# A change to a kernel

A Trainium2 kernel in raw Bass. Each change is traced through the code before it is run; then its result is given, and at the end why.

## The inputs

From the reference program:

~~~python
D_MODEL = 1024
BATCH = 1
SEQ = 512
DEPTH = 1
EPS = 1e-6
A_GROUPS = 8
A_GROUP_DIM = D_MODEL // A_GROUPS
A_WIDTH = A_GROUPS * A_GROUP_DIM
CHUNK = 128
B_HEADS = 8
B_HEAD_DIM = D_MODEL // 16
B_V_DIM = 2 * B_HEAD_DIM
QK_WIDTH = B_HEADS * 2 * B_HEAD_DIM
B_WIDTH = B_HEADS * B_V_DIM
Q_BLOCK = 128
IN_COLS = 2 * A_WIDTH + 2 * QK_WIDTH + B_WIDTH
N_GROUPS = 4
EXPERTS_PER_GROUP = 8
N_EXPERTS = N_GROUPS * EXPERTS_PER_GROUP
TOP_K = 2
D_EXPERT = D_MODEL // 4
MOE_BLOCK = 128
MEM_LEN = 256
HEAD_DIM = 64
NSA_HEADS = 8
NSA_GROUPS = 2
NSA_HPG = NSA_HEADS // NSA_GROUPS
NSA_WIDTH = NSA_HEADS * HEAD_DIM
KV_WIDTH = NSA_GROUPS * HEAD_DIM
CMP_BLOCK = 32
CMP_STRIDE = 16
CMP_HIDDEN = 256
SLC_BLOCK = 64
SLC_TOPK = 16
WINDOW = 512
NSA_Q_BLOCK = 64
FORCE = 1e6
CONV_WIDTH = 512
CONV_KSIZE = 31
MEM_HEADS = 4
MEM_HEAD_DIM = 128
MEM_WIDTH = MEM_HEADS * MEM_HEAD_DIM
N_BRANCH = 3
D_FF = -(-8 * D_MODEL // (3 * 256)) * 256
RMS_EPS = 1e-6
LN_EPS = 1e-5
def setup_inputs(seed=0):
    out = dict(first_inputs(seed))
    for name, value in second_inputs(seed + 1).items():
        if name != "x":
            out[name + "_2"] = value
    return out
def setup_inputs(seed=0):
    import zlib
    import numpy as np
    out = dict(_drawn_inputs(seed))
    spreads = {}
    factors = {'v_norm_g': 3.743,
     'b_s': 2.961,
     'q_norm_g': 4.238,
     'k_norm_g': 2.86,
     'lambda_k1': 5.195,
     'lambda_q2': 5.584,
     'sub_norm_g': 3.944,
     'b_gate': 3.786,
     'b_rg': 5.837,
     'b_re': 4.757,
     'norm_mix_2': 8.0,
     'nsa_qk_norm_2': 8.0,
     'cmp_pos_2': 46.296,
     'conv_b_2': 47.61,
     'conv_ln_g_2': 40.009,
     'conv_ln_b_2': 198.599,
     'norm_mem_2': 8.0,
     'mem_qk_norm_2': 8.0,
     'norm_ffn_2': 14.405}
    for name, (base, spread) in spreads.items():
        noise = np.random.default_rng([zlib.crc32(name.encode()), seed]).standard_normal(out[name].shape)
        drawn = base * np.exp(spread * noise) if base else spread * noise
        out[name] = __import__('jax').numpy.asarray(drawn.astype(out[name].dtype))
    for name, factor in factors.items():
        out[name] = (out[name] * factor).astype(out[name].dtype)
    return out
~~~

## The kernel

This version passes the check below. Parts that the changes do not touch are left out, as marked.

~~~python
from contextlib import ExitStack
import numpy as np
import concourse.bass as bass
from concourse import mybir
ALU = mybir.AluOpType
ACT = mybir.ActivationFunctionType
F32 = mybir.dt.float32
AX = mybir.AxisListType.X
P = 128
D = 1024
T = 512
KD = D // P
NT = T // P
HEADS1 = 8
EXPERTS, GROUPS, EPG, DFE = 32, 4, 8, 256
# ... lines 16 to 30 left out
RS = 4
R32 = mybir.dt.float32r
CPE = 3 * FE
PAIRS = EPG // 2
SLOTS = 64
# ... lines 36 to 47 left out
MOE0, MOE1 = C0["moe"], C0["moe"] + EXPERTS * CPE
CMP0, CMP1 = C0["cmp"], C0["cmp"] + 8
# ... lines 50 to 55 left out
def split_no(c):
    return c if c < MOE0 else c - (MOE1 - MOE0) - (CMP1 - CMP0 if c >= CMP1 else 0)
# ... lines 58 to 90 left out
def block_program(nc, xT, memT, stream, small, rows, outT, cT_dram, x_dram, gates_dram, tok_dram):
    with ExitStack() as ctx:
# ... lines 93 to 96 left out
        psum = ctx.enter_context(nc.psum_tensor("psum", [P, 8, 512], F32))
        area_at = -(-nc.sbuf_base // 32) * 32
# ... lines 99 to 103 left out
        high_at = -(-nc.sbuf_base // 32) * 32
# ... lines 105 to 136 left out
        weights_used = sem("weights_used")
# ... lines 138 to 141 left out
        def tile(i, n=512):
            return area[:, i, 0:n]
# ... lines 144 to 151 left out
        X = 0
        VA = K
        HF, HG, CBT = 48, 8, 24
        SQ1, XG, XT, LS = 48, 32, 16, 56
        HH, HL, Q2, QM, KSW, KM, VM, VSW, UP, CV, ON = 8, 16, 24, 28, 32, 34, 36, 38, 40, 4, 0
# ... lines 157 to 162 left out
        def rounded(name, first, shape):
            return nc.alloc_sbuf_tensor_at(name, shape, R32, offset=area_at + 2048 * first)
        xt = area[:, XT:XT + 8, :].rearrange("p (t a) b -> p t (a b)", t=NT)
        rows_in = area[:, 24:32, :].rearrange("p (q a) b -> p q (a b)", q=PAIRS)
# ... lines 167 to 176 stand in the diff
        rsl = [area[:, 58, 8 + PAIRS * x:8 + PAIRS * x + PAIRS] for x in range(2)]
        WCOL = EPG + 2
        cbx = row[:, 384:384 + NT * GROUPS * WCOL].rearrange("p (i g n) -> p i g n", i=NT, g=GROUPS)
        idx = nc.alloc_sbuf_tensor_at("idx", [P, 2 * PAIRS], mybir.dt.uint32, offset=area_at + 2048 * 58 + 64)
        posm = row[:, 0:160].rearrange("p (i e) -> p i e", i=NT)
        slot = row[:, 160:224]
        before = row[:, 256:384]
        flag = sb("flag", [1, 8])
        flag_i = ctx.enter_context(nc.sbuf_tensor("flag_i", [1, 8], mybir.dt.int32))
        st = {}
        for part in ("sq", "sum", "root", "out"):
            st["norm" + part] = sem(f"norm_{part}")
# ... lines 189 to 194 left out
        S = lambda name: st[name]
        HB = {"qk": 0, "kv": 16, "q2": 18, "km": 26}
        NB = {"n1": 0, "nx": 1, "nm": 2, "nf": 3}
# ... lines 198 to 313 left out
        def _(pool):
# ... lines 315 to 350 left out
            def split(lo, hi):
                turns = (hi - lo) // 12
                with pool.Fori(0, turns) as t:
                    for j in range(12):
                        low(t * 12 + (split_no(lo) + j + 1), lo + j)
                for c in range(lo + 12 * turns, hi):
                    low(split_no(c) + 1, c)
            def low(count, c):
                pool.wait_ge(w_hi, count)
                for n in (slice(0, 512), slice(512, CH)):
                    ins = nc.gpsimd.tensor_tensor(ring_lo[:, c % RS, n], ring[:, c % R, n],
                                                  ring_hi[:, c % RS, n].bitcast(F32), ALU.subtract)
                ins.then_inc(w_lo, 1)
# ... lines 364 to 370 left out
            for n in range(2 * KD):
                c = C0["gate1"] + RS + n
                low(split_no(c) + 1, c)
                if n % 2:
# ... lines 375 to 377 left out
                    nc.gpsimd.tensor_tensor(tr(YAL + k), tile(U + k), tr(YAH + k).bitcast(F32), ALU.subtract).then_inc(
# ... lines 379 to 386 left out
            nc.gpsimd.iota(slot, pattern=[[1, SLOTS]], base=1, channel_multiplier=0,
                           allow_small_or_imprecise_dtypes=True).then_inc(S("consts2"), 1)
            pool.wait_ge(S("consts2"), 1)
            nc.gpsimd.memset(before, 1.0).then_inc(S("consts2"), 1)
            pool.wait_ge(S("consts2"), 2)
            nc.gpsimd.affine_select(out=before, in_=before, compare_op=ALU.is_gt, fill=0.0, base=0,
                                    pattern=[[1, P]], channel_multiplier=-1).then_inc(S("consts2"), 1)
            nc.gpsimd.iota(cbx[:, :, :, EPG + 1], pattern=[[P, NT], [0, GROUPS]], base=0, channel_multiplier=1,
                           allow_small_or_imprecise_dtypes=True).then_inc(S("consts2"), 1)
# ... lines 396 to 407 left out
            crowded = pool.value_load(flag_i[0:1, 0:1], min_val=0, max_val=1)
            with pool.If(crowded == 1):
# ... lines 410 to 412 left out
                with pool.Fori(0, GROUPS) as g:
                    pool.wait_ge(S("fb_hid"), g * (EPG * FE) + 1)
                    for e in range(EPG):
                        pool.dma_start(tile(CBT + e), cT_dram[bass.ds(g * EPG + e, 1), :].partition_broadcast(
                            P).rearrange("p a n -> p (a n)")).then_inc(S("cb_in"), 16)
# ... lines 418 to 424 stand in the diff
                tap, c = divmod(s, 2)
                c += 2
                src, w = upad[:, c, tap:tap + T], par("convw", c * TAPS + tap)
                if tap == 0:
                    ins = nc.gpsimd.tensor_scalar(tile(CV + c), src, w, par("convb", c), ALU.mult, ALU.add)
                else:
                    term = tile(KVC + s % 2)
                    pool.wait_ge(S("conv_pool"), s - 1)
                    link(nc.gpsimd.tensor_scalar(term, src, w, 0.0, ALU.mult, ALU.add))
                    ins = nc.gpsimd.tensor_tensor(tile(CV + c), tile(CV + c), term, ALU.add)
                ins.then_inc(S("conv_pool"), 1)
            for n in range(3 * KD):
                for s in range(3 * n, min(3 * n + 3, 2 * TAPS)):
                    conv_step(s)
                c = C0["gate2"] + RS + n
                low(split_no(c) + 1, c)
            split(C0["merge2"] + RS, NCHUNK)
        @block.tensor
        def _(pe):
            def wait_chunk(c):
                pe.wait_ge(w_lo, split_no(c) + 1)
            def mm(out, lhsT, rhs, first, last):
                return nc.tensor.matmul(out, lhsT, rhs, start=first, stop=last)
# ... lines 448 to 453 left out
            def by_tile(c, bank, rhs, n=T, off=0, nk=KD, used=True):
# ... lines 455 to 457 left out
                if used:
                    ins.then_inc(weights_used, 1)
                return ins
            def token_sums(sq, k, last):
                for t in range(NT):
                    ins = mm(psum[:, t, 0:1], sq[:, P * t:P * t + P], ones[:, 0:1], k == 0, last)
                return ins
            def spread_rstd(count, bank=7):
                if count == 1:
                    pe.wait_ge(consts, 16)
                wide(4, 6)
                pe.wait_ge(S("rstd_ok"), count)
                for t in range(NT):
                    ins = mm(psum[:, bank, P * t:P * t + P], root[:, 1, t:t + 1].to_broadcast([P, P]), ident[:], True,
                             True)
                ins.then_inc(S("rstd_bc"), 1)
                wide(3, 6)
# ... lines 475 to 477 left out
            def norm_sum(name, sq, n=T, bank=7):
                for k in range(KD):
                    pe.wait_ge(S("normsq"), KD * NB[name] + k + 1)
                    ins = mm(psum[:, bank, 0:n], ones[:], sq(k), k == 0, k == KD - 1)
                ins.then_inc(S("normsum"), 1)
            def token_major(c, banks, lhs, nt, ready):
                for kp in range(4):
# ... lines 485 to 492 left out
                    ins.then_inc(weights_used, 1)
# ... lines 494 to 661 left out
            for m in range(2):
                k = KD - 1
                mm3(psum[:, m, :], parts(C0["out1"] + m, P * k, P * k + P), (tr(MGH + k), tr(MGL + k)), False,
                    True).then_inc(weights_used, 1)
# ... lines 666 to 690 left out
            pe.wait_ge(S("sq_sum"), KD - 2)
# ... lines 692 to 696 left out
            pe.wait_ge(S("consts2"), 4)
# ... lines 698 to 712 left out
            def turn_sel(g, p, bank):
                for i in range(NT):
                    ins = nc.tensor.transpose(psum[:, bank, P * i:P * i + P],
                                              sel[:, i, P * p:P * p + P].bitcast(F32), ident[:])
                ins.then_inc(S("sp_t"), 1)
            def weigh(g, p, bank, at, first=0):
                for i in range(NT):
                    ins = mm(psum[:, bank, at + first:at + WCOL], sel[:, i, P * p:P * p + P].bitcast(F32),
                             cbx[:, i, g, first:WCOL], i == 0, i == NT - 1)
                return ins
# ... lines 723 to 728 stand in the diff
                    return arrived(c, 0)
                def turn_rows(g, p, half):
                    pe.wait_ge(S(f"rows_in{p}"), 16 * (g + 1))
                    if p == 0 and g >= 2:
                        pe.wait_ge(S("sp_x"), 16 * (g - 1) - 1 + half)
# ... lines 734 to 740 left out
                def scatter(g, half, m):
                    if m == 0:
                        pe.wait_ge(S("sp_yl"), PAIRS * g + 2 * half + 2)
                        pe.wait_ge(S("sp_selT"), PAIRS * (g + 1))
                    if half == 0 and m < 2 and g < GROUPS - 1:
                        pe.wait_ge(S("sp_gd" if m else "sp_ga"), PAIRS * (g + 2))
                    elif g or half or m >= 2:
                        pe.wait_ge(S("sp_x"), KD * (2 * g + half) + m - 1)
                    for p in (2 * half, 2 * half + 1):
                        for x, t in enumerate((yt_hi, yt_lo)):
                            ins = mm(psum[:, 5 + m % 2, :], t[:, p, P * m:P * m + P], selT[g % 2][:, p, :],
                                     p % 2 == 0 and x == 0, p % 2 == 1 and x == 1)
                    ins.then_inc(S("sp_s"), 1)
# ... lines 754 to 784 left out
                def unit(g, n):
                    more = g < GROUPS - 1
                    if g == 0 and n < 12:
                        opening(n)
                    elif n < 4:
                        if n == 0 and more:
                            pe.wait_ge(S("sp_sel"), PAIRS * (g + 2))
                            pe.wait_ge(S("sp_selT"), PAIRS * (g + 1))
                            for p in range(PAIRS):
                                ins = weigh(g + 1, p, 7, WCOL * p)
                            ins.then_inc(S("sp_c"), 1)
                        if g:
                            scatter(g - 1, 1, 2 * n)
                            scatter(g - 1, 1, 2 * n + 1)
                    elif n < 8:
                        if more:
                            if n == 4:
                                pe.wait_ge(S("sp_cs"), 2 * (g + 2))
                            else:
                                pe.wait_ge(S("sp_selT"), PAIRS * (g + 1) + n - 4)
                            turn_sel(g + 1, n - 4, 7)
                    elif n < 12:
                        if more:
                            turn_rows(g + 1, n - 8, 0)
                            turn_rows(g + 1, n - 8, 1)
                    elif n < 16:
                        scatter(g, 0, 2 * n - 24)
                        scatter(g, 0, 2 * n - 23)
                def between(g, p, step):
                    if p == 0 and step in (1, 4, 7):
                        unit(g, step // 3)
                    elif p and step in (1, 4, 7, 10):
                        unit(g, 4 * p - 1 + step // 3)
                def first(g, p, kps):
                    for kp in kps:
                        w = [chunk(g, GC["h", p] + 2 * kp + ex) for ex in range(2)]
                        for k in (2 * kp, 2 * kp + 1):
                            if k == 0 or k == 4:
                                pe.wait_ge(S("sp_gd" if k else "sp_ga"), PAIRS * g + p + 1)
                            for ex in range(2):
                                s0 = P * p + SLOTS * ex
                                ins = mm(psum[SLOTS * ex:SLOTS * ex + SLOTS, p % 2, :],
                                         tile(HGS[g % 2] + k)[:, s0:s0 + SLOTS],
                                         w[ex][:, 512 * (k % 2):512 * (k % 2) + 512], k == 0, k == KD - 1)
                                if k == 2 * kp + 1:
                                    ins.then_inc(weights_used, 1)
                            between(g, p, k)
                def turn(g, p):
                    pe.wait_ge(S("sp_hid"), g * PAIRS + p + 1)
                    for f in range(FE):
                        ins = nc.tensor.transpose(psum[:, 2, P * f:P * f + P],
                                                  root[:, 0, 256 * (p % 2) + P * f:256 * (p % 2) + P * f + P],
# ... lines 837 to 853 stand in the diff
                            if p < PAIRS - 1:
                                between(g, p + 1, 8 + 2 * f + half)
# ... lines 856 to 858 left out
                for g in range(GROUPS):
                    first(g, 0, range(4))
                    for p in range(1, PAIRS):
                        first(g, p, (0, 1))
# ... lines 863 to 873 stand in the diff
                pe.wait_ge(S("rt_out"), 2)
                mm(psum[:, 5, :], ones[:], tile(SQ1), True, False)
# ... lines 876 to 881 left out
                with pe.Fori(0, GROUPS) as g:
                    for step, p in SEQ:
                        if step == "h":
                            pe.wait_ge(S("fb_hid"), g * (EPG * FE) + (2 * FE * p + 1))
                            pe.wait_ge(S("fb_add"), g * (PAIRS * KD) + (KD * max(p - 1, 0) + 1))
                            for kp in range(4):
                                for ex in range(2):
# ... lines 889 to 896 left out
                                    ins.then_inc(weights_used, 1)
                        else:
                            pe.wait_ge(S("fb_hid"), g * (EPG * FE) + (2 * FE * min(p + 2, PAIRS) + 1))
                            w2s = {}
                            for m in range(KD):
                                pe.wait_ge(S("fb_add"), g * (PAIRS * KD) + max(KD * p + m - 4 + 2, 1))
                                for x in range(4):
# ... lines 904 to 908 left out
                                             tile(HG + 4 * (p % 2) + FE * ex + f), x == 0, x == 3)
                                    if m == KD - 1:
# ... lines 911 to 916 stand in the diff
                    pe.wait_ge(loads[(MOE0 + i) % R], 16 * landed(c) + turns)
                    return ring[:, (MOE0 + i) % R, :]
                x, half = divmod(i - R, 2)
                pe.wait_ge(S(f"more{x}"), 16 * ((c - MOE0) // RM + 1) + turns)
# ... lines 921 to 935 stand in the diff
                for t in range(NT):
                    for kk in range(4):
                        k = 4 * kp + kk
                        if t == 0:
                            pe.wait_ge(S("normout"), KD * NB["nx"] + k + 1)
                        ins = mm3(psum[:, t, 0:256], tokens(HH, HL)(k, t), parts(c, 256 * kk, 256 * kk + 256),
                                  k == 0, k == KD - 1)
                ins.then_inc(weights_used, 1)
# ... lines 944 to 962 left out
            for kv in range(2):
                pe.wait_ge(S("kv_xp"), 4 * kv + 4)
                for q in range(4):
# ... lines 966 to 973 left out
                    ins.then_inc(weights_used, 1)
# ... lines 975 to 987 left out
            pe.wait_ge(S("normroot"), NB["nm"] + 1)
            normed("q2", q2_entries())
            pe.wait_ge(S("normout"), KD * NB["nm"] + 8)
            normed("km", km_entries(), prior=lambda j: pe.wait_ge(S("hdout"), HB["q2"] + 5 + j))
            for kp in range(4):
# ... lines 993 to 999 left out
                ins.then_inc(weights_used, 1)
            pe.wait_ge(S("hdout"), HB["km"] + 4)
            pe.wait_ge(S("vm_out"), 2)
            def gate2(n, ks):
# ... lines 1004 to 1010 left out
                if KD - 1 in ks:
                    ins.then_inc(weights_used, 1)
# ... lines 1013 to 1134 left out
            token_sums(tile(SCR2), 0, True).then_inc(S("normsum"), 1)
# ... lines 1136 to 1171 left out
        def _(act):
            def A(out, in_, f, bias=0.0, scale=1.0, accum=None):
                if accum is not None:
                    return nc.scalar.activation(out, in_, f, bias=bias, scale=scale, accum_out=accum)
                return nc.scalar.activation(out, in_, f, bias=bias, scale=scale)
            used = [0]
            def high(c):
                act.wait_ge(loads[c % R], 16 * landed(c))
                A(ring_hi[:, c % RS, :], ring[:, c % R, :], ACT.Copy).then_inc(w_hi, 1)
# ... lines 1181 to 1187 left out
            def norm(name, src, sq, n=T, ready=None, bank=7, then=None):
                for k in range(KD):
                    if ready is not None:
                        ready(k)
                    A(sq(k), src(k), ACT.Square).then_inc(S("normsq"), 1)
                if then is not None:
                    then()
                act.wait_ge(S("normsum"), NB[name] + 1)
                if n == T and name != "n2":
                    A(root[:, 1, 0:NT], psum[:, 0:NT, 0], ACT.Sqrt, bias=eps[:, 0:1], scale=1.0 / D).then_inc(
                        S("normroot"), 1)
                    return
                A(root[:, 0, 0:n], psum[:, bank, 0:n], ACT.Sqrt, bias=eps[:, 0:1], scale=1.0 / D).then_inc(
                    S("normroot"), 1)
# ... lines 1202 to 1271 left out
            for hf in range(2):
                follow(C0["vb"] + 4 * hf + 4)
                for t in range(NT):
                    A(vb[:, t, 512 * hf:512 * hf + 512], psum[:, 4 * hf + t, :], ACT.Copy).then_inc(S("v_out"), 1)
# ... lines 1276 to 1278 left out
            def gate1(u):
                if u % 2 == 0 and 2 <= u <= 4 * KD:
                    n = u // 2 - 1
                    act.wait_ge(weights_used, C0["gate1"] + n + 1)
                    if n >= 2:
                        act.wait_ge(S(f"gate_kept{n % 2}"), 16 * (n // 2))
                    A(tile(STAGE1 + n % 2), psum[:, 7, :], ACT.Copy).then_inc(S("gate_raw"), 1)
# ... lines 1286 to 1302 left out
            A(root[0:8, 0, :], psum[0:8, 6, :], ACT.Sqrt, eps[0:8, 0:1], 1.0 / P).then_inc(S("onroot"), 1)
            act.wait_ge(S("gates_in0"), 16 * 2 * KD)
            for j in range(2):
                for m in range(KD):
# ... lines 1307 to 1309 left out
                    if j and m:
                        act.wait_ge(S("merged"), m)
                        act.dma_start(tile(X + m - 1), xT[m - 1]).then_inc(x_in, 16)
            act.wait_ge(S("merged"), KD)
            act.dma_start(tile(X + KD - 1), xT[KD - 1]).then_inc(x_in, 16)
# ... lines 1315 to 1317 left out
            def preload(f, at):
                A(flag[0:1, at:at + 1], eps[0:1, 0:1], f)
            def x1_rows(m):
                act.wait_ge(S("xt_t"), m + 1)
                A(xt[:, :, P * m:P * m + P], psum[:, 4 + m % 2, :].rearrange("p (t n) -> p t n", t=NT),
                  ACT.Copy).then_inc(S("xt_out"), 1)
# ... lines 1324 to 1328 left out
            for m in range(KD - 1):
                after_out1(m)
                A(tile(SQ1 + m), tile(X + m), ACT.Square).then_inc(S("x1_sq"), 1)
                A(tile(XG + m), tile(X + m), ACT.Copy, 0.0, par("norm2", m)).then_inc(S("xg"), 1)
# ... lines 1333 to 1336 left out
            A(tile(SQ1 + KD - 1), tile(X + KD - 1), ACT.Square).then_inc(S("x1_sq"), 1)
            x1_rows(KD - 2)
            act.wait_ge(S("lg_mm"), 1)
            A(rs[:, 8, :], psum[:, 7, 256:260], ACT.Sqrt, eps[:, 0:1], 1.0 / D).then_inc(S("rt_root"), 1)
            x1_rows(KD - 1)
            preload(ACT.Exp, 3)
            act.wait_ge(S("rt_max"), 1)
            A(rt[:, 1, :, 0:GROUPS], rt[:, 1, :, 0:GROUPS], ACT.Exp).then_inc(S("rt_exp"), 1)
            act.wait_ge(S("rt_max"), 2)
            A(rs[:, 5, :], rs[:, 4, :], ACT.Exp).then_inc(S("rt_exp"), 1)
            preload(ACT.Silu, 4)
            def turned_sel(g, p, bank):
                act.wait_ge(S("sp_t"), g * PAIRS + p + 1)
                A(selT[g % 2][:, p, :], psum[:, bank, :], ACT.Copy).then_inc(S("sp_selT"), 1)
            def gathered():
                def rows_even(g, p):
                    act.wait_ge(S("sp_g"), 2 * (g * PAIRS + p) + 1)
                    A(area[:, HGS[g % 2]:HGS[g % 2] + 4, P * p:P * p + P],
                      psum[:, 5, :].rearrange("p (k n) -> p k n", k=4), ACT.Copy).then_inc(S("sp_ga"), 1)
                def silu(g, p):
                    act.wait_ge(weights_used, g * CPG + (C0["moe"] + GC["h", p] + 8))
                    if p == 0:
                        act.wait_ge(S("sp_cs"), 2 * (g + 1))
                    if p >= 2:
# ... lines 1361 to 1367 stand in the diff
                for p in range(PAIRS):
                    rows_even(0, p)
                silu(0, 0)
                for p in range(PAIRS):
# ... lines 1372 to 1390 stand in the diff
                    if more:
                        turned_sel(g + 1, 0, 7)
                    silu(g, 1)
# ... lines 1394 to 1400 stand in the diff
                    silu(g, 2)
# ... lines 1402 to 1413 stand in the diff
                with act.Fori(0, GROUPS) as g:
                    for n in range(EPG):
                        for f in range(FE):
# ... lines 1417 to 1422 stand in the diff
                dense()
# ... lines 1424 to 1433 stand in the diff
            follow(C0["vsw"] + 2)
            for t in range(NT):
                A(vsw[:, t, :], psum[:, t, 0:256], ACT.Copy).then_inc(S("vsw_out"), 1)
# ... lines 1437 to 1441 left out
            for j in range(2):
                follow(C0["kv2"] + 3 + j)
                A(tile(KVC + j), psum[:, 2 + j, :], ACT.Copy).then_inc(S("kv_raw"), 1)
            act.wait_ge(S("kv_raw"), 2)
            for j in range(2):
                src = tile(KVC + j).rearrange("p (n two) -> p two n", two=2)
                for g in range(2):
                    for par_ in range(2):
                        A(x2[64 * par_:64 * par_ + 64, j, g, :], src[64 * g:64 * g + 64, par_, :], ACT.Copy).then_inc(
# ... lines 1451 to 1462 left out
            for g in range(2):
                if g == 0:
                    A(vc[0:NCMP, :, :], psum[0:NCMP, 5, 0:128].rearrange("p (g n) -> p g n", g=2), ACT.Copy).then_inc(
                        S("cmp_out"), 1)
            act.wait_ge(S("cmp_mm"), 2)
            A(root[0:64, 0, 0:2 * NCMP], psum[0:64, 6, 0:2 * NCMP], ACT.Sqrt, eps[0:64, 0:1], 1.0 / 64).then_inc(
                S("cmp_root"), 1)
            act.wait_ge(S("cmp_out"), 4)
            norm("nm", lambda k: mem_tiles[:, k, :], lambda k: mem_sq[:, k, :], MEM,
                 ready=lambda k: act.wait_ge(mem_in, 16 * KD) if k == 0 else None, bank=0)
            act.wait_ge(S("normout"), KD * NB["nm"] + 8)
# ... lines 1474 to 1477 left out
            for t in range(2):
                A(tile(VM + t), psum[:, 6 + t, :], ACT.Copy).then_inc(S("vm_out"), 1)
            act.wait_ge(S("hdsum"), HB["km"] + 4)
            def gate2_out(n):
                act.wait_ge(weights_used, C0["gate2"] + n + 1)
                if n >= 2:
                    act.wait_ge(S(f"gate_kept{n % 2}"), 16 * (KD + n // 2))
                A(root[:, n % 2, :], psum[:, 7, :], ACT.Copy).then_inc(S("gate_raw"), 1)
# ... lines 1486 to 1489 left out
            def nsa_turned(u, x):
# ... lines 1491 to 1494 left out
                if x < 4:
                    A(tile(PT2 + x, n), psum[:, 4 + x % 2, 0:n], ACT.Copy).then_inc(S("npt"), 1)
                else:
                    A(nsa_cpt(x - 4), psum[0:NCMP, 4 + x % 2, 0:P], ACT.Copy).then_inc(S("npt"), 1)
# ... lines 1499 to 1581 left out
        def _(dve):
# ... lines 1583 to 1590 left out
            def split(hi, lo, raw):
                link(V.tensor_copy(hi, raw))
                return V.tensor_tensor(lo, raw, hi.bitcast(F32), ALU.subtract)
            def norm(name, src, raw, hi, lo, gain, n=T, bc=0):
                dve.wait_ge(S("normroot"), NB[name] + 1)
                if bc:
                    V.reciprocal(root[:, 1, 0:NT], root[:, 1, 0:NT]).then_inc(S("rstd_ok"), 1)
                    dve.wait_ge(S("rstd_bc"), bc)
                else:
                    link(V.reciprocal(root[:, 0, 0:n], root[:, 0, 0:n]))
                for k in range(KD):
                    ins = V.scalar_tensor_tensor(out=raw(k), in0=src(k), scalar=par(gain, k),
                                                 in1=psum[:, 7, :] if bc else root[:, 0, 0:n],
                                                 op0=ALU.mult, op1=ALU.mult)
                    if hi is not None:
                        link(ins)
                        ins = split(hi(k), lo(k), raw(k))
                    ins.then_inc(S("normout"), 1)
# ... lines 1609 to 1788 left out
                V.tensor_tensor(tile(SQ1), tile(SQ1), tile(SQ1 + k), ALU.add).then_inc(S("sq_sum"), 1)
# ... lines 1790 to 1817 left out
            V.tensor_tensor(GX[:, :, 0:GROUPS], gl, bc(rs[:, 0, :], GROUPS), ALU.subtract).then_inc(S("rt_max"), 1)
# ... lines 1819 to 1829 left out
            V.tensor_tensor(EQ[:, :, 0:EXPERTS], h1, h2, ALU.add).then_inc(S("rt_out"), 1)
            V.tensor_tensor(rs[:, 4, :], rs[:, 2, :], rs[:, 1, :], ALU.subtract).then_inc(S("rt_max"), 1)
# ... lines 1832 to 1837 left out
            def select(g, p):
                V.tensor_tensor(sel[:, :, P * p:P * p + P].rearrange("p i (e s) -> p i e s", e=2),
                                slot.unsqueeze(1).unsqueeze(1).to_broadcast([P, NT, 2, SLOTS]),
                                posm[:, :, g * EPG + 2 * p:g * EPG + 2 * p + 2].unsqueeze(3).to_broadcast(
                                    [P, NT, 2, SLOTS]), ALU.is_equal).then_inc(S("sp_sel"), 1)
# ... lines 1843 to 1848 left out
            V.tensor_scalar(flag_i[0:1, 0:1], flag[0:1, 0:1], float(SLOTS), None, ALU.is_gt).then_inc(S("flag_ok"), 1)
# ... lines 1850 to 1863 left out
            V.tensor_copy(cbx[:, :, :, 0:EPG], CB[:, :, 0:EXPERTS].rearrange("p i (g e) -> p i g e", g=GROUPS)).then_inc(
                S("rt_out"), 1)
            def gathered():
                def select_next(g):
                    dve.wait_ge(S("sp_t"), PAIRS * g)
                    for p in range(PAIRS):
                        select(g, p)
                def weighed(g):
# ... lines 1872 to 1878 left out
                    for ex in range(2):
                        half = slice(SLOTS * ex, SLOTS * ex + SLOTS)
# ... lines 1881 to 1893 left out
                                           op0=ALU.mult, op1=ALU.mult).then_inc(S("sp_hid"), 1)
                def turned(g, p):
                    dve.wait_ge(S("sp_T"), g * PAIRS + (p + 1))
# ... lines 1897 to 1902 stand in the diff
                                    ALU.subtract).then_inc(S("sp_yl"), 1)
# ... lines 1904 to 1911 stand in the diff
                rows_odd(0, 2)
                rows_odd(0, 3)
                hidden(0, 0)
                dve.wait_ge(S("sp_t"), PAIRS)
                select(1, 0)
                select(1, 1)
                turned(0, 0)
# ... lines 1919 to 1922 left out
                low(0, 0)
                turned(0, 1)
# ... lines 1925 to 1928 left out
                low(0, 1)
                rows_odd(1, 2)
                rows_odd(1, 3)
                turned(0, 2)
# ... lines 1933 to 1938 left out
                for g in range(1, GROUPS):
                    more = g < GROUPS - 1
# ... lines 1941 to 1949 left out
                    turned(g, 0)
                    hidden(g, 1)
                    low(g, 0)
                    turned(g, 1)
                    if g < GROUPS - 2:
                        select_next(g + 2)
                    if more:
                        rows_odd(g + 1, 0)
                    hidden(g, 2)
                    if more:
                        rows_odd(g + 1, 1)
                        rows_odd(g + 1, 2)
                    low(g, 1)
                    if more:
                        rows_odd(g + 1, 3)
                    turned(g, 2)
# ... lines 1966 to 1974 stand in the diff
                dve.wait_ge(S("fb_root"), 1)
                V.reciprocal(root[:, 0, :], root[:, 0, :]).then_inc(S("fb_root"), 1)
                dve.wait_ge(S("fb_root"), 2)
                for k in range(KD):
                    V.scalar_tensor_tensor(out=tile(HF + k), in0=tile(X + k), scalar=par("norm2", k), in1=root[:, 0, :],
# ... lines 1980 to 1984 left out
                with dve.Fori(0, GROUPS) as g:
                    dve.wait_ge(S("cb_in"), g * (16 * EPG) + 16 * EPG)
                    for step, p in SEQ:
# ... lines 1988 to 1997 left out
                        else:
                            for m in range(KD):
                                if m < KD - 1:
                                    dve.wait_ge(S("fb_y"), g * (PAIRS * (KD - 1)) + ((KD - 1) * p + m + 1))
                                else:
                                    dve.wait_ge(weights_used, g * CPG + (C0["moe"] + GC[step, p] + 4))
                                dve.wait_ge(S("fb_add"), g * (PAIRS * KD) + max(KD * (p - 1) + m + 2, 1))
                                V.tensor_tensor(tile(X + m), tile(X + m), psum[:, 4 + m % 4, :], ALU.add).then_inc(
                                    S("fb_add"), 1)
                dve.wait_ge(S("fb_add"), GROUPS * PAIRS * KD + 1)
                dve.sem_inc(S("sp_x"), 2 * GROUPS * KD)
            dve.wait_ge(S("flag_ok"), 1)
            crowded = dve.value_load(flag_i[0:1, 0:1], min_val=0, max_val=1)
            with dve.If(crowded == 1):
# ... lines 2012 to 2017 stand in the diff
            link(V.memset(upad[:, :, 0:TAPS - 1], 0.0))
            pos = sml[:, S0["pos"][0]:S0["pos"][1]].rearrange("p (k l) -> p k l", k=2)
            dve.wait_ge(S("stored"), 16 * KD)
            for kv in range(2):
                dve.wait_ge(S("kv_x2"), 4 * kv + 4)
                for g in range(2):
                    src = x2[:, kv, g, :].rearrange("p (n l) -> p l n", l=8)
                    for lh in range(2):
                        ins = V.tensor_tensor(xp[kv][:, 8 * lh:8 * lh + 8, g, :], src[:, :, lh:lh + NCMP],
                                              pos[:, kv, 8 * lh:8 * lh + 8].unsqueeze(2).to_broadcast([P, 8, NCMP]),
                                              ALU.add)
# ... lines 2029 to 2037 left out
            for g in range(2):
                s = slice(NCMP * g, NCMP * g + NCMP)
# ... lines 2040 to 2047 left out
            def splits(u):
                if 1 <= u <= 4:
                    dve.wait_ge(S("nov"), u)
                    split(tr(ONH + u - 1), tr(ON + u - 1), tile(ON + u - 1)).then_inc(S("br_split"), 1)
                if u >= 8 and u % 4 == 0:
                    j = u // 4 - 2
                    dve.wait_ge(S("mov"), j + 1)
                    split(tr(OMH + j), tr(OMS[j]), tile(OMS[j])).then_inc(S("br_split"), 1)
            attention("mem", between=splits)
            dve.wait_ge(S("ln_sum"), 1)
            for c in range(CONVT):
                V.scalar_tensor_tensor(out=tile(CV + c), in0=psum[:, 6, :], scalar=-1.0 / (CONVT * P), in1=tile(CV + c),
                                       op0=ALU.mult, op1=ALU.add).then_inc(S("ln_d"), 1)
            dve.wait_ge(S("mov"), 4)
            split(tr(OMH + 3), tr(OMS[3]), tile(OMS[3])).then_inc(S("br_split"), 1)
# ... lines 2063 to 2067 left out
            for c in range(CONVT):
                dve.wait_ge(S("ln_out"), c + 1)
                split(tr(CVH + c), tr(CV + c), tile(CV + c)).then_inc(S("br_split"), 1)
            shared = 0
            for p in range(4):
                done = {0: 0, 1: 0}
                for e, (m, br) in enumerate(merge_order(p)):
# ... lines 2075 to 2078 left out
                    if merge_freed(p, m, br):
                        dve.wait_ge(weights_used, C0["merge2"] + merge_freed(p, m, br))
# ... lines 2081 to 2085 left out
                    if done[m % 2] == 3:
# ... lines 2087 to 2089 left out
                        split(tr(MGH2[m]), tr(GATES2[1][m]), g[1]).then_inc(S("merged"), 1)
            dve.wait_ge(x_in, 8 * KD + 2 * 16 * KD)
            for m in range(KD):
                if m >= 2:
                    add_square("nf", SCR2, m - 1)
                dve.wait_ge(weights_used, C0["out2"] + m + 1)
                V.tensor_tensor(tile(X3 + m), psum[:, m % 4, :], tile(X3 + m), ALU.add).then_inc(S("x_added"), 1)
# ... lines 2097 to 2180 left out
~~~

## The check

Each version is built for the chip and then run in the instruction-level simulator with its race detector on. The run must end, and the outputs must be finite and agree with the reference within bounds. A version can fail by a data race, a semaphore race, a deadlock, NaN or inf, wrong values, a read of memory that it has not written, or a refusal by the build. The simulator fills memory that was never written with NaN and refuses most reads of bytes that still belong to an earlier tile.

## Change 1, to the kernel above

~~~diff
--- before.py
+++ after.py
@@ -167,10 +167,12 @@
         yt_hi = rounded("yt_hi", 32, [P, PAIRS, D])
         yt_lo = rounded("yt_lo", 40, [P, PAIRS, D])
         sel = nc.alloc_sbuf_tensor_at("sel", [P, NT, 512], R32, offset=high_at)
-        selT = [nc.alloc_sbuf_tensor_at(f"selT{x}", [P, PAIRS, 512], R32, offset=high_at + 4 * 512 * (NT + x * PAIRS))
+        selT = [nc.alloc_sbuf_tensor_at(f"selT{x}", [P, PAIRS, 512], R32, offset=high_at + 4 * 512 * (NT + 2 * x * PAIRS))
                 for x in range(2)]
         ring2 = [nc.alloc_sbuf_tensor_at(f"more{x}", [P, 2, CH], F32, offset=at) for x, at in enumerate(
-            (high_at + 4 * 512 * (NT + 2 * PAIRS), area_at + 2048 * XT, area_at + 2048 * (XT + 4)))]
+            (high_at + 4 * 512 * (NT + PAIRS), area_at + 2048 * XT, area_at + 2048 * (XT + 4)))]
+        LAST2 = (0, 7)
+        LASTX = (5, 6, 1, 2, 4, 7, 5, 6)
         HGS = (HG, HF)
         hT = [area[:, 56 + x, 0:256].rearrange("p (f n) -> p f n", f=FE) for x in range(2)]
         cs = [area[:, 58, PAIRS * x:PAIRS * x + PAIRS] for x in range(2)]
@@ -418,7 +420,19 @@
             with pool.Else():
                 for g in range(1, GROUPS):
                     fetch(g)
-            split(MOE1, CMP0)
+            pool.wait_ge(weights_used, MOE1 - 4)
+            low(split_no(MOE1) + 1, MOE1)
+            low(split_no(MOE1 + 1) + 1, MOE1 + 1)
+            for n, (a, b) in enumerate(((0, 1), (2, 3), (0, 2))):
+                pool.wait_ge(S("normsq"), KD * NB["nx"] + max(a, b) + 1)
+                if n == 2:
+                    pool.wait_ge(S("consts2"), 6)
+                nc.gpsimd.tensor_tensor(tile(Q2 + a), tile(Q2 + a), tile(Q2 + b), ALU.add).then_inc(S("consts2"), 1)
+            pool.wait_ge(S("sp_x"), KD * 2 * GROUPS)
+            low(split_no(MOE1 + 2) + 1, MOE1 + 2)
+            low(split_no(MOE1 + 3) + 1, MOE1 + 3)
+            for c in range(MOE1 + RS, CMP0):
+                low(split_no(c) + 1, c)
             split(CMP1, C0["gate2"] + RS)
             pool.wait_ge(S("conv_u"), CONVT)
             def conv_step(s):
@@ -723,6 +737,14 @@
             for p in range(PAIRS):
                 pe.wait_ge(S("sp_sel"), p + 1)
                 weigh(0, p, p, 0, EPG + 1).then_inc(S("sp_c"), 1)
+            def nx_sums():
+                pe.wait_ge(S("consts2"), 7)
+                token_sums(tile(Q2), 0, False)
+                pe.wait_ge(S("sq_sum"), KD - 2 + 1)
+                token_sums(tile(Q2 + 4), 4, False)
+                pe.wait_ge(S("sq_sum"), KD - 2 + 2)
+                token_sums(tile(Q2 + 6), 6, True).then_inc(S("normsum"), 1)
+                spread_rstd(2)
             def gathered():
                 def chunk(g, c):
                     c += C0["moe"] + g * CPG
@@ -837,17 +859,18 @@
                                                   ident[:])
                     ins.then_inc(S("sp_T"), 1)
                 def second(g, p):
+                    last = g == GROUPS - 1 and p == PAIRS - 1
                     pe.wait_ge(S("sp_hT"), g * PAIRS + p + 1)
                     if g == 0 and p == 0:
                         pe.wait_ge(S("sp_selT"), PAIRS)
-                    if g or p:
+                    if (g or p) and not last:
                         pe.wait_ge(S("sp_yl"), g * PAIRS + p)
                     for f in range(FE):
                         w = [chunk(g, GC["w", p] + 2 * f + ex) for ex in range(2)]
                         for half in range(2):
                             for ex in range(2):
                                 s0 = SLOTS * ex
-                                ins = mm(psum[s0:s0 + SLOTS, 3 + half, :], hT[p % 2][:, f, s0:s0 + SLOTS],
+                                ins = mm(psum[s0:s0 + SLOTS, LAST2[half] if last else 3 + half, :], hT[p % 2][:, f, s0:s0 + SLOTS],
                                          w[ex][:, 512 * half:512 * half + 512], f == 0, f == FE - 1)
                                 if half:
                                     ins.then_inc(weights_used, 1)
@@ -863,11 +886,32 @@
                         turn(g, p - 1)
                         first(g, p, (2, 3))
                         second(g, p - 1)
-                    unit(g, 15)
+                    if g < GROUPS - 1:
+                        unit(g, 15)
                     turn(g, PAIRS - 1)
+                    if g == GROUPS - 1:
+                        unit(g, 15)
                     second(g, PAIRS - 1)
+                g = GROUPS - 1
+                def last_scatter(p, m):
+                    for x, t in enumerate((yt_hi, yt_lo)):
+                        ins = mm(psum[:, LASTX[m], :], t[:, p, P * m:P * m + P], selT[g % 2][:, p, :],
+                                 p % 2 == 0 and x == 0, p % 2 == 1 and x == 1)
+                    return ins
+                pe.wait_ge(S("sp_yl"), PAIRS * g + PAIRS - 1)
+                for m in range(4):
+                    if m < 2:
+                        pe.wait_ge(S("sp_x"), KD * 2 * g + KD - 1 + m)
+                    last_scatter(PAIRS - 2, m)
                 for m in range(KD):
-                    scatter(GROUPS - 1, 1, m)
+                    if m % 4 == 0:
+                        pe.wait_ge(S("sp_yl"), PAIRS * GROUPS + m // 4)
+                    if m >= 6:
+                        pe.wait_ge(S("sp_x"), KD * (2 * g + 1) + m - 5)
+                    if m >= 4:
+                        last_scatter(PAIRS - 2, m)
+                    last_scatter(PAIRS - 1, m).then_inc(S("sp_s"), 1)
+                nx_sums()
             def dense():
                 for q in range(PAIRS):
                     pe.wait_ge(S(f"rows_in{q}"), 16)
@@ -911,6 +955,7 @@
                                         ins.then_inc(weights_used, 1)
                                 if m < KD - 1:
                                     ins.then_inc(S("fb_y"), 1)
+                nx_sums()
             def arrived(c, turns):
                 i = (c - MOE0) % RM
                 if i < R:
@@ -921,15 +966,10 @@
                 return ring2[x][:, half, :]
             pe.wait_ge(S("flag_ok"), 1)
             crowded = pe.value_load(flag_i[0:1, 0:1], min_val=0, max_val=1)
-            with pe.If(crowded == 1):
+            with pe.If(crowded == 0):
+                gathered()
+            with pe.Else():
                 dense()
-            with pe.Else():
-                gathered()
-            for k in range(KD):
-                pe.wait_ge(S("normsq"), KD * NB["nx"] + k + 1)
-                ins = token_sums(tile(Q2 + k), k, k == KD - 1)
-            ins.then_inc(S("normsum"), 1)
-            spread_rstd(2)
             for kp in range(2):
                 c = C0["vsw"] + kp
                 wait_chunk(c)
@@ -1361,7 +1401,7 @@
                         act.wait_ge(S("sp_T"), g * PAIRS + (p - 1))
                     A(root[:, 0, 256 * (p % 2):256 * (p % 2) + 256], psum[:, p % 2, 0:256], ACT.Silu, 0.0,
                       rsl[g % 2][:, p:p + 1]).then_inc(S("sp_silu"), 1)
-                def high(g, p):
+                def high_pair(g, p):
                     act.wait_ge(weights_used, g * CPG + (C0["moe"] + GC["w", p] + 4))
                     A(yt_hi[:, p, :].rearrange("p (a b) -> p a b", a=2), psum[:, 3:5, :], ACT.Copy).then_inc(
                         S("sp_yh"), 1)
@@ -1372,19 +1412,19 @@
                     turned_sel(0, p, (4, 7)[p % 2])
                 silu(0, 1)
                 turned_sel(1, 0, 7)
-                high(0, 0)
+                high_pair(0, 0)
                 turned_sel(1, 1, 7)
                 turned_sel(1, 2, 7)
                 silu(0, 2)
                 turned_sel(1, 3, 7)
                 rows_even(1, 0)
                 rows_even(1, 1)
-                high(0, 1)
+                high_pair(0, 1)
                 rows_even(1, 2)
                 rows_even(1, 3)
                 silu(0, 3)
-                high(0, 2)
-                high(0, 3)
+                high_pair(0, 2)
+                high_pair(0, 3)
                 for g in range(1, GROUPS):
                     more = g < GROUPS - 1
                     silu(g, 0)
@@ -1394,7 +1434,7 @@
                     if more:
                         turned_sel(g + 1, 1, 7)
                         turned_sel(g + 1, 2, 7)
-                    high(g, 0)
+                    high_pair(g, 0)
                     if more:
                         turned_sel(g + 1, 3, 7)
                         rows_even(g + 1, 0)
@@ -1402,12 +1442,25 @@
                     if more:
                         rows_even(g + 1, 1)
                         rows_even(g + 1, 2)
-                    high(g, 1)
+                    high_pair(g, 1)
                     if more:
                         rows_even(g + 1, 3)
                     silu(g, 3)
-                    high(g, 2)
-                    high(g, 3)
+                    if more:
+                        high_pair(g, 2)
+                        high_pair(g, 3)
+                g = GROUPS - 1
+                preload(ACT.Sqrt, 5)
+                act.wait_ge(S("sp_t"), PAIRS * GROUPS)
+                high(MOE1)
+                high(MOE1 + 1)
+                high_pair(g, 2)
+                act.wait_ge(S("sp_s"), KD * 2 * g)
+                high(MOE1 + 2)
+                high(MOE1 + 3)
+                act.wait_ge(weights_used, MOE1)
+                for x in range(2):
+                    A(yt_hi[:, PAIRS - 1, 512 * x:512 * x + 512], psum[:, LAST2[x], :], ACT.Copy).then_inc(S("sp_yh"), 1)
             def dense():
                 act.wait_ge(S("fb_sum"), 1)
                 A(root[:, 0, :], psum[:, 5, :], ACT.Sqrt, bias=eps[:, 0:1], scale=1.0 / D).then_inc(S("fb_root"), 1)
@@ -1417,6 +1470,9 @@
                             act.wait_ge(weights_used, g * CPG + (C0["moe"] + GC["h", n // 2] + 7 + n % 2))
                             act.wait_ge(S("fb_hid"), g * (EPG * FE) + (max(FE * n + f - 1, 0) + 1))
                             A(root[:, f, :], psum[:, 4 * (n % 2) + 2 * f, :], ACT.Silu).then_inc(S("fb_silu"), 1)
+                preload(ACT.Sqrt, 5)
+                for c in range(RS):
+                    high(MOE1 + c)
             act.wait_ge(S("flag_ok"), 1)
             crowded = act.value_load(flag_i[0:1, 0:1], min_val=0, max_val=1)
             with act.If(crowded == 1):
@@ -1424,10 +1480,7 @@
             with act.Else():
                 gathered()
             used[0] = MOE1
-            def loads2():
-                for c in range(RS):
-                    high(MOE1 + c)
-            norm("nx", lambda k: tile(X + k), lambda k: tile(Q2 + k), then=loads2,
+            norm("nx", lambda k: tile(X + k), lambda k: tile(Q2 + k),
                  ready=lambda k: act.wait_ge(S("sp_x"), KD * (2 * GROUPS - 1) + k + 1))
             for k in range(KD):
                 act.dma_start(x_dram[k], tile(X + k)).then_inc(S("stored"), 16)
@@ -1897,6 +1950,13 @@
                     V.tensor_copy(hT[p % 2], psum[:, 2, 0:256].rearrange("p (f n) -> p f n", f=FE)).then_inc(
                         S("sp_hT"), 1)
                 def low(g, p):
+                    if g == GROUPS - 1 and p == PAIRS - 1:
+                        for x in range(2):
+                            dve.wait_ge(S("sp_yh"), PAIRS * GROUPS + x)
+                            c = slice(512 * x, 512 * x + 512)
+                            V.tensor_tensor(yt_lo[:, p, c], psum[:, LAST2[x], :], yt_hi[:, p, c].bitcast(F32),
+                                            ALU.subtract).then_inc(S("sp_yl"), 1)
+                        return
                     dve.wait_ge(S("sp_yh"), g * PAIRS + (p + 1))
                     V.tensor_tensor(yt_lo[:, p, :].rearrange("p (a b) -> p a b", a=2), psum[:, 3:5, :],
                                     yt_hi[:, p, :].bitcast(F32).rearrange("p (a b) -> p a b", a=2),
@@ -1904,8 +1964,8 @@
                 def scattered(g, half, lo, hi):
                     for m in range(lo, hi):
                         dve.wait_ge(S("sp_s"), KD * (2 * g + half) + m + 1)
-                        V.tensor_tensor(tile(X + m), tile(X + m), psum[:, 5 + m % 2, :], ALU.add).then_inc(
-                            S("sp_x"), 1)
+                        bank = LASTX[m] if (g, half) == (GROUPS - 1, 1) else 5 + m % 2
+                        V.tensor_tensor(tile(X + m), tile(X + m), psum[:, bank, :], ALU.add).then_inc(S("sp_x"), 1)
                 rows_odd(0, 0)
                 rows_odd(0, 1)
                 weighed(0)
@@ -1966,9 +2026,12 @@
                     scattered(g, 0, 0, 2)
                     hidden(g, 3)
                     scattered(g, 0, 2, 6)
+                    if not more:
+                        turned(g, 3)
                     low(g, 2)
                     scattered(g, 0, 6, 8)
-                    turned(g, 3)
+                    if more:
+                        turned(g, 3)
                 low(GROUPS - 1, 3)
                 scattered(GROUPS - 1, 1, 0, 8)
             def dense():
@@ -2012,6 +2075,9 @@
                 dense()
             with dve.Else():
                 gathered()
+            for k in (4, 6):
+                dve.wait_ge(S("normsq"), KD * NB["nx"] + k + 2)
+                V.tensor_tensor(tile(Q2 + k), tile(Q2 + k), tile(Q2 + k + 1), ALU.add).then_inc(S("sq_sum"), 1)
             norm("nx", lambda k: tile(X + k), lambda k: tile(SCR2 + k), lambda k: tr(HH + k), lambda k: tr(HL + k),
                  "normmix", bc=2)
             normed("kv", kv_entries(), lambda j, to: tile(to))
~~~

### Trace

1. The diff, in order.
 - Addresses: `selT[1]` moves from 2 KiB unit NT+PAIRS to NT+2*PAIRS, and `more0` to NT+PAIRS. New tables are `LAST2=(0,7)` and `LASTX=(5,6,1,2,4,7,5,6)`.
 - Pool: `split(MOE1, CMP0)` becomes explicit `low` calls, three adds on Q2 counted in `consts2`, and waits on `weights_used`, `normsq` and `sp_x`.
 - PE: `nx_sums` goes into both branches. The last `second` writes banks 0 and 7 without a `sp_yl` wait, `unit(3,15)` follows `turn`, the final scatter is rewritten, and the If is inverted.
 - ACT: `high(g,p)` is renamed `high_pair`. Early `high(MOE1..MOE1+3)`, a Sqrt preload and the split last `yt_hi` copy are new, and `loads2` is gone.
 - DVE: a two-part last `low`, `LASTX` banks, `turned(3,3)` earlier, and two adds on Q2+4 and Q2+6 counted in `sq_sum`.

2. Addresses, in 2 KiB units from high_at: sel 0-3, selT[0] 4-7, more0 8-11 (2*1024*4 = 8 KiB), selT[1] 12-15. The four keep the former total of 16 units. If ring_hi and ring_lo (4 chunks of 4 KiB each) are the aliased tenants, ring_hi 0,1 = sel, ring_hi 2,3 = selT[0], ring_lo 0,1 = more0, ring_lo 2,3 = selT[1]. Those allocations, C0 and R are left out. `split` unrolls 12 turns, which fits RS = 4 with R = 6. Then RM = 12 and 192 MoE chunks end a whole cycle.

3. Does the early load of more0 reach live ring_lo data? Its old place was the later pair of ring_lo slots. Its new place holds chunks whose last use is earlier in PE order if MOE0 is a multiple of 4. A loader wait adequate for the old place then covers the new one. The loader wait and the C0 values are left out.

4. Pool `low(MOE1)` and `low(MOE1+1)` write ring_lo 0,1 after `pool.wait_ge(weights_used, MOE1 - 4)`. With RM = 12, MoE indices 186 and 187 are the last tenants of more0, and 188-191 lie in more1 and more2. The wait means index 187 is consumed. Matmuls complete in program order, as the Trainium skill's TensorE page says, so the count covers them. The later lows write selT[1] after `sp_x` 64, which follows every scatter read.

5. ACT `high(MOE1)` and `high(MOE1+1)` overwrite sel after `sp_t` 16. The `weigh(3,...)` reads precede `turn_sel(3,...)` on PE, so they are covered. `high(MOE1+2)` and `high(MOE1+3)` overwrite selT[0] after `sp_s` 48. Groups 0 to 2 yield 3*16 = 48, and group 3 reads selT[1]. That closes.

6. Can those highs deadlock before `high_pair(3,2)`? They need ring loads into slots last held by indices 180-183. Those are consumed by `first(3,3)` and earlier. That work needs silu(3,2) and earlier hidden work, all of which precedes the new highs. `second(3,2)` waits `sp_yl` 14, supplied by high_pair(3,1) and low(3,1). No cycle appears in the printed lines.

7. `turn(3,3)` waits `sp_hid` 16. DVE reaches `hidden(3,3)` after scattered m=0,1, served by unit 12. It then needs m=2..5, from units 13 and 14, both issued inside earlier `first`/`second` calls (unit 14 at step 10). `turned(3,3)` then needs only `sp_T` 16. Unit 15 waits `sp_x` 53 and 54, given by m=4 and m=5, which precede `turned`. So `second(3,3)` obtains hT with no circular wait.

8. Do banks 0 and 7 still have readers? Bank 0's pair 2 gate and up values are consumed by silu(3,2) and hidden(3,2), waited through `sp_hid` 15 in turn(3,2). Bank 7's last reader is turned_sel(3,3). `scatter(3,0,0)` waits `sp_selT` 16 before `second(3,3)`. Both close.

9. Last `yt`: ACT waits `weights_used` MOE1, which the final half=1 matmul supplies after half 0. Fifteen `high_pair` calls give `sp_yh` 15, and the split copies give 16 and 17. DVE waits 16+x, then raises `sp_yl` to 16 and 17. PE waits 16 at m=0 (columns 0-511) and 17 at m=4 (columns 512-1023). The halves and counts match.

10. Final scatter banks.
 - m=0 waits `sp_x` 55, which frees bank 5 (m=6 of half 0). m=1 waits 56, which frees bank 6.
 - m=2 uses bank 1: hidden(3,3) is done through `sp_hid` 16. m=3 uses bank 2: hT was copied before `sp_hT` 16.
 - m=4 uses bank 4: `sp_yl` 15 ends the pair 2 reads. m=5 uses bank 7: `sp_yl` 17 ends the last reads.
 - m=6 and m=7 wait 57 and 58, the DVE adds of m=0 and m=1 that free banks 5 and 6.
 Each bank gets start on pair 2 hi and stop on pair 3 lo. Groups open together lie in separate banks, so no `first_mm` clears another's bits. `sp_s` reaches 56+m+1, as DVE waits.

11. Sums of squares: Pool forms 0+1, 2+3, then their sum, with `normsq` 10, 12 and 11. The printed Pool increments of `consts2` total 4 and PE earlier waits 4, so the adds give 5, 6, 7. The third add waits 6, so both inputs have landed. DVE adds 4+5 and 6+7 after `normsq` 14 and 16. The earlier `sq_sum` total fits KD-2 = 6, so 7 and 8 match. Lines that might raise either semaphore are partly left out, but the old waits equal the printed totals. All eight squares are included once, and fp32 SBUF operands are legal on Pool.

12. Do token sums in banks 0-3 collide with DVE scatter reads? `consts2` 7 requires squares 0-3, hence `sp_x` 60, so banks 1 and 2 are read. Bank 0 ended at `sp_yl` 16 and bank 3 at `sp_yl` 15. Bank 7 for `spread_rstd` follows `sq_sum` 8, which DVE issues after all its adds. The body of `wide` is left out; if it fills bank 6, that bank is free by then. Each bank's start is k=0 only, and k=4 and 6 accumulate.

13. Dense branch: DVE lifts `sp_x` by 64, ACT dense issues the four highs, and Pool and DVE adds lie outside the branches. `nx_sums` is served there. PE's inverted condition selects the same branches as the other engines. In ACT `gathered` the rename leaves `high(c)` reachable. The preload writes unused `flag` column 5. Later highs under `follow` keep the same starting point, `used[0] = MOE1`.

14. `low` for c from MOE1+4 replaces the Fori with the same `split_no(c)+1` counts. Slot reuse is gated by `w_hi`, itself behind `follow`, whose body is left out. No changed order shows.

15. No fault is found. The riskiest access is the early overwrite of more0, sel and selT by the ring copies. It is closed by `weights_used` MOE1-4, `sp_t` 16, `sp_s` 48 and `sp_x` 64, subject to chunk alignment in lines left out. The final scatter's banks are closed by step 10. The forecast is a pass, with the remaining doubt in the unseen loader waits.

Verdict before the run: it passes the check (chance of passing: 82 in 100).

### Result

The version passed the check. It also gave the right result on a Trainium2 chip.

## Why change 1 passed

A near version failed with a data race:

~~~text
PsumBankConflict: PSUM bank conflict (core 0): PE WRITE(psum) and the earlier DVE READ(psum) both use PSUM bank 3, partitions 0-31, and nothing orders them: the earlier instruction is DVE instruction #606 and engine PE is only synchronized with DVE instructions through #605.
Prior Instruction I-15228 : DVE TensorTensor wait:S[sp_s]>=61 out=[dt.float32@area_set+2048:[[30720, 128], [1, 512]]] in=[dt.float32@area_set+2048:[[30720, 128], [1, 512]], dt.float32@psum_set+1536:[[4096, 128], [1, 512]]] op=AluOpType.add  update:S[sp_x]++1
[cut]
~~~

From that version to this one:

~~~diff
--- before.py
+++ after.py
@@ -173,5 +173,5 @@
             (high_at + 4 * 512 * (NT + PAIRS), area_at + 2048 * XT, area_at + 2048 * (XT + 4)))]
         LAST2 = (0, 7)
-        LASTX = (5, 6, 1, 2, 3, 4, 5, 6)
+        LASTX = (5, 6, 1, 2, 4, 7, 5, 6)
         HGS = (HG, HF)
         hT = [area[:, 56 + x, 0:256].rearrange("p (f n) -> p f n", f=FE) for x in range(2)]
~~~

The place that could break most easily is the first token sum after the last scatter. `token_sums(tile(Q2), 0, False)` writes banks 0 to 3, and PE starts it after `pe.wait_ge(S("consts2"), 7)`. The Pool adds behind that count need squares 0 to 3. ACT takes square k only at `sp_x` 57+k, so PE is ordered after `sp_x` 60: the DVE adds of m=0 to m=3, and no more.

Any bank from 0 to 3 used for m=4 or later is therefore unprotected. `LASTX = (5, 6, 1, 2, 4, 7, 5, 6)` puts m=2 and m=3 in banks 1 and 2, and m=4 and m=5 in banks 4 and 7. Bank 3 is last read by `low(3,2)`, which `sp_yl` 15 covers. Bank 7 is rewritten only in `spread_rstd(2)`, after `sq_sum` 8, which DVE raises behind all its scatter adds.

The near version had `(5, 6, 1, 2, 3, 4, 5, 6)`. Its message names the DVE add with `sp_s>=61`, which is 56+4+1, so m=4, reading `psum_set+1536`, bank 3. PE was synchronised only through #605, likely the m=3 add, which gives `sp_x` 60. The PE write is likely token sum t=3.

The deciding rule is the skill's PSUM page and the message: two engines on one bank and quadrant must be ordered, whichever columns they touch.

The trace in hindsight. The forecast was right. Step 12 decided it: it derives `sp_x` 60 from `consts2` 7, lists the DVE reads of banks 0 to 3 and places the bank 7 rewrite after `sq_sum` 8. The near version's message fits that same bound. Step 10 supplied the bank of every m. Step 15 named the ring overwrites as riskiest and credited the banks to step 10 alone.

Steps 2 and 3 rested on left-out lines: the ring_hi and ring_lo aliases, R = 6 and the loader waits. Step 12 left the body of `wide` open, step 14 that of `follow`. The simulator pass shows no race there in the run made, and the chip gave the right result; the exact aliasing stays unprinted.

To carry over. When a phase that writes several PSUM banks is released by partial progress of an earlier phase, compute the exact count its wait implies, then check that no later step of the earlier phase still reads one of those banks.
